# A change to a kernel

A Trainium2 kernel in raw Bass. Each change is traced through the code before it is run; then its result is given, and at the end why.

## The inputs

From the reference program:

~~~python
D_MODEL = 1024
BATCH = 1
SEQ = 512
DEPTH = 2
N_MIXERS = 2
HEAD_DIM = 64
N_HEADS = D_MODEL // HEAD_DIM
N_KV_HEADS = N_HEADS // 4
GROUP = N_HEADS // N_KV_HEADS
Q_DIM = N_HEADS * HEAD_DIM
KV_DIM = N_KV_HEADS * HEAD_DIM
QKV_DIM = Q_DIM + 2 * KV_DIM
WINDOW = 128
BLOCK = 128
ROT_DIM = HEAD_DIM // 4
ROPE_THETA = 500000.0
CONV_CH = D_MODEL
CONV_WIDTH = 31
D_FF = 2816
FFN_RES_WEIGHT = 0.5
NORM_EPS = 1e-6
LN_EPS = 1e-5
N_ATTN_LAYERS = (DEPTH + 1) // 2
N_CONV_LAYERS = DEPTH // 2
kernel_name = "hybrid_swa_sink_conformer_conv_macaron"
_drawn_inputs = setup_inputs
def setup_inputs(seed: int = 0) -> dict:
    key = jax.random.key(seed)
    ks = jax.random.split(key, 20)
    def nrm(k, shape, scale):
        return jax.random.normal(k, shape, jnp.float32) * scale
    na, nc = N_ATTN_LAYERS, N_CONV_LAYERS
    return {
        "x": nrm(ks[0], (BATCH, SEQ, D_MODEL), 1.0),
        "norm_pre": 1.0 + nrm(ks[1], (DEPTH, 3, D_MODEL), 0.05),
        "norm_post": 1.0 + nrm(ks[2], (DEPTH, 3, D_MODEL), 0.05),
        "w_ffn_in": nrm(ks[3], (DEPTH, 2, D_MODEL, 2 * D_FF), D_MODEL ** -0.5),
        "w_ffn_out": nrm(ks[4], (DEPTH, 2, D_FF, D_MODEL), D_FF ** -0.5),
        "attn_w_qkv": nrm(ks[5], (na, D_MODEL, QKV_DIM), D_MODEL ** -0.5),
        "attn_b_qkv": nrm(ks[6], (na, QKV_DIM), 0.02),
        "attn_w_o": nrm(ks[7], (na, Q_DIM, D_MODEL), Q_DIM ** -0.5),
        "attn_b_o": nrm(ks[8], (na, D_MODEL), 0.02),
        "attn_sinks": nrm(ks[9], (na, N_HEADS), 0.5),
        "conv_w_pw1": nrm(ks[10], (nc, D_MODEL, 2 * CONV_CH), D_MODEL ** -0.5),
        "conv_b_pw1": nrm(ks[11], (nc, 2 * CONV_CH), 0.02),
        "conv_w_dw": nrm(ks[12], (nc, CONV_WIDTH, CONV_CH), CONV_WIDTH ** -0.5),
        "conv_b_dw": nrm(ks[13], (nc, CONV_CH), 0.02),
        "conv_ln_g": 1.0 + nrm(ks[14], (nc, CONV_CH), 0.05),
        "conv_ln_b": nrm(ks[15], (nc, CONV_CH), 0.02),
        "conv_w_pw2": nrm(ks[16], (nc, CONV_CH, D_MODEL), CONV_CH ** -0.5),
        "conv_b_pw2": nrm(ks[17], (nc, D_MODEL), 0.02),
    }
def setup_inputs(seed=0):
    import zlib
    import numpy as np
    out = dict(_drawn_inputs(seed))
    spreads = {}
    factors = {'attn_sinks': 3.917, 'conv_b_pw1': 4.851, 'conv_ln_b': 5.182, 'conv_b_pw2': 3.273}
    for name, (base, spread) in spreads.items():
        noise = np.random.default_rng([zlib.crc32(name.encode()), seed]).standard_normal(out[name].shape)
        drawn = base * np.exp(spread * noise) if base else spread * noise
        out[name] = __import__('jax').numpy.asarray(drawn.astype(out[name].dtype))
    for name, factor in factors.items():
        out[name] = (out[name] * factor).astype(out[name].dtype)
    return out
~~~

## The kernel

This version passes the check below. Parts that the changes do not touch are left out, as marked.

~~~python
from contextlib import ExitStack
import numpy as np
import concourse.bass as bass
from concourse import mybir
F32 = mybir.dt.float32
F32R = mybir.dt.float32r
BF16 = mybir.dt.bfloat16
ALU = mybir.AluOpType
ACT = mybir.ActivationFunctionType
AX = mybir.AxisListType
P = 128
D = 1024
T = 512
KD = D // P
# ... lines 15 to 17 left out
HEADS, KV, HD = 16, 4, 64
GROUP = HEADS // KV
ROT, THETA = HD // 4, 500000.0
NB = T // P
CW = 31
RING = 4
BLK = 8
SLOT = BLK * P
EPS, LN_EPS = 1e-6, 1e-5
PH = 4
# ... lines 28 to 33 stand in the diff
NAT = 2
CONVS = KD - NAT
EARLY = 4
SUBS = 6
HALF_WEIGHT = (0, 2, 3, 5)
FFN_SLOTS = 2 * KF + KD * len(FFN_GROUPS)
QKV_SLOTS, DOWN_SLOTS, PW1_SLOTS = 12, KD, 2 * KD
FFN0 = 0
QKV = FFN0 + FFN_SLOTS
# ... lines 43 to 50 left out
for _name, _n in (("pre", SUBS * KD), ("post", SUBS * KD), ("b_qk", 10), ("b_o", KD), ("b_pw1", 2 * KD),
                  ("ln_g", KD), ("ln_b", KD), ("b_pw2", KD),
# ... lines 53 to 55 left out
N_COLS = _at
# ... lines 57 to 59 left out
def build_program(nc, stream, xT, cols_in, rope_c, rope_s, ident_in, ident_b_in, mask_in, mats_in, conv_in,
                  u_dram, z_dram, outT):
    ctx = ExitStack()
    with ctx:
        def sb(name, shape, dt=F32):
            return ctx.enter_context(nc.sbuf_tensor(name, shape, dt))
        def sem(name):
            return ctx.enter_context(nc.semaphore(name))
# ... lines 68 to 74 left out
        G, U = sb("gate_tmp", [P, 2, T]), sb("up_tmp", [P, 2, T])
        ss = sb("sum_sq", [P, T])
        sq = sb("sq_tmp", [P, 2, T])
        r_pre = sb("r_pre", [P, T])
        cols = sb("cols", [P, N_COLS])
        rc, rs = sb("rope_cos", [P, T]), sb("rope_sin", [P, T])
# ... lines 81 to 84 left out
        qT = sb("qT", [P, KD, T])
        kT = sb("kT", [P, 2, T])
# ... lines 87 to 96 left out
        u = [Vf[:, i * T:(i + 1) * T] for i in range(2)]
        al = a_lo[:, :, :].bitcast(F32).rearrange("p a n -> p (a n)")
        ug = al[:, 0:2 * GROUPS * (PAD + NT)].rearrange("p (i g n) -> p i g n", i=2, g=GROUPS)
        conv_c = sb("conv_consts", [P, P + CONVS * GROUPS + NAT * (CW + 1) + P + PH - 1])
        same_q, b_dw = conv_c[:, 0:P], conv_c[:, P:P + CONVS * GROUPS]
        at = P + CONVS * GROUPS
        w_nat = [[conv_c[:, at + c * CW + i:at + c * CW + i + 1] for i in range(CW)] for c in range(NAT)]
        at += NAT * CW
        b_nat = [conv_c[:, at + c:at + c + 1] for c in range(NAT)]
        at += NAT
        phase = [conv_c[:, at + PH - 1 - q:at + PH - 1 - q + P] for q in range(PH)]
# ... lines 108 to 114 stand in the diff
        kf = kT[:, :, :].rearrange("p a n -> p (a n)")
        zg = [z.rearrange("p (g n) -> p g n", g=GROUPS) for z in
              (kf[:, 0:T], kf[:, T:2 * T], rc[:, :], rs[:, :], U[:, 1, :], G[:, 1, :])]
        zsq_sum, *zsq = [z.rearrange("p (g n) -> p g n", g=GROUPS) for z in (G[:, 0, :], U[:, 0, :], ss[:, :])]
        m0, dl, var = sb("mean_early", [P, NT]), sb("mean_rest", [P, NT]), sb("var", [P, NT])
        dl_sq, std = m0, var
        early = sq[:, 0, :].rearrange("p (j n) -> p j n", j=EARLY)
        y = qT
        yv = y[:, :, :].rearrange("p a n -> p (a n)")
        u_nat = [yv[:, NAT * T + c * (CW - 1 + T):NAT * T + (c + 1) * (CW - 1 + T)] for c in range(NAT)]
        nat_acc = [y[:, KD - NAT + c, :] for c in range(NAT)]
# ... lines 126 to 134 stand in the diff
        WO_BANKS = 4, 5
        A_LAST, B_LAST, BCAST_LAST = (6, 7, 0), (1, 2, 3), bank[0]
        OUT_BANKS = 6, 7, 1, 2
        PE_OUT, PE_FULL = len(OUT_BANKS), 2
        gains = [G[:, :, :].rearrange("p a n -> p (a n)")[:, k * P:(k + 1) * P] for k in range(PE_OUT)]
        last_sq = sq[:, 1, :], sq[:, 0, :], U[:, 0, :]
        def keys(n):
            return 2 * P if n else P
# ... lines 143 to 157 left out
        s_evac = sem("slot_evacuated")
# ... lines 159 to 164 left out
        s_bc, s_rpre = sem("rms_broadcast"), sem("r_pre_ready")
# ... lines 166 to 174 left out
        s_mats = [sem(f"tap_matrix_loaded{i}") for i in range(MATS)]
# ... lines 176 to 180 left out
        s_cv, s_zg = sem("group_convolved"), sem("z_groups_ready")
        s_early = sem("early_groups_added")
        s_tap, s_m0bc, s_nat = sem("tap_added"), sem("early_mean_broadcast"), sem("direct_chunk_centred")
        s_nsq, s_nsum = sem("direct_chunk_squared"), sem("direct_chunks_added")
        s_m0mm, s_m0, s_zc = sem("early_mean_summed"), sem("early_mean_ready"), sem("z_centred")
# ... lines 186 to 193 left out
        HALVES = slice(0, T // 2), slice(T // 2, T)
        def col(name, i):
            return cols[:, COLS[name] + i:COLS[name] + i + 1]
        def blk(ring, s, k, width=P):
            return ring[:, s, k * width:(k + 1) * width]
        block = ctx.enter_context(nc.Block())
        @block.sync
        def _(sp):
            PRE = SUBS * KD
            sp.dma_start(cols[:, 0:PRE], cols_in[:, 0:PRE]).then_inc(s_pre, 16)
            for k in range(KD):
                at = slice(k * P, (k + 1) * P)
                sp.dma_start(h[:, k, :], xT[at, :]).then_inc(s_h0[k], 16)
                sp.dma_start(first_raw[:, :, at], stream[0:RING, :, at].rearrange("s p n -> p s n")
                             ).then_inc(s_raw0[k], 16)
                if k == 2:
                    sp.dma_start(cols[:, PRE:], cols_in[:, PRE:]).then_inc(s_cols, 16)
            for s in range(RING):
                sp.dma_start(raw[:, s, :], stream[RING + s, :, :]).then_inc(s_raw[s], 16)
            def load(n, s):
                sp.wait_ge(s_lo, n + (1 - RING))
                sp.dma_start(raw[:, s, :], stream[bass.ds(n, 1), :, :].rearrange("a p n -> p (a n)")
                             ).then_inc(s_raw[s], 16)
            def loads(turn0, turn1):
                with sp.Fori(turn0, turn1) as i:
                    for s in range(RING):
                        load(RING * i + s, s)
# ... lines 221 to 237 stand in the diff
                sp.dma_start(by_groups(z_dram, i), zg[i]).then_inc(s_zd[i % 4], 16)
            def load_y(i):
                sp.wait_ge(s_zd[i % 4], 16 * (i // 4 + 1))
                sp.dma_start(y[:, NAT + i, :], z_dram[i, :, :]).then_inc(s_y[NAT + i], 16)
            conv_turn = (PW1 + 2 * RING) // RING
            loads(2, conv_turn)
            for j in range(KD):
                n = PW1 + 2 * RING + 2 * j
# ... lines 246 to 249 left out
                if j == 0:
                    sp.wait_ge(s_root, 3 * 4 + 1)
                    load_matrices(0)
                if j >= NAT:
                    store_u(j - NAT)
                    load_groups(j - NAT)
            load_matrices(CONVS - 1)
            for i in range(EARLY):
                store_z(i)
            sp.wait_ge(s_nat, NAT)
            for i in range(EARLY):
                load_y(i)
            store_z(4)
            sp.wait_ge(s_sqmm, 1)
# ... lines 264 to 267 left out
            def store(done, first, m, tok):
                sp.wait_ge(done, (SUBS - 1) * KD + m - first + 1)
                sp.dma_start(outT[m * P:(m + 1) * P, tok], h[:, m, tok]).then_inc(s_out, 16)
# ... lines 271 to 274 left out
            sp.wait_ge(s_out, 16 * (KD - PE_FULL + KD - PE_OUT + PE_OUT))
        @block.gpsimd
        def _(pool):
# ... lines 278 to 282 left out
            def swap(c, x):
                half = ROT // 2
                pool.wait_ge(s_qb, c + 1)
                for o in range(0, P, HD):
                    pool.dma_start(swapped[c][o:o + half, :], x[o + half:o + ROT, :]).then_inc(s_swap[c], 16)
                    pool.dma_start(swapped[c][o + half:o + ROT, :], x[o:o + half, :]).then_inc(s_swap[c], 16)
# ... lines 289 to 295 left out
            for i in range(2):
                nc.gpsimd.memset(ug[:, i, :, 0:PAD], 0.0).then_inc(s_zeros, 1)
# ... lines 298 to 301 left out
        def _(pe):
# ... lines 303 to 348 left out
            def four_slots(n0, x, out, hi_ready, lo_ready):
                for k in range(KD - 2):
                    pe.wait_ge(*hi_ready(k))
                    for s in range(RING):
                        if k == 0:
                            pe.wait_ge(s_lo, n0 + s + 1)
                            pe.wait_ge(s_evac, n0 + s - RING + 1)
# ... lines 356 to 366 left out
            def first_four(n0, sub):
# ... lines 368 to 370 left out
                def upper(k, tok):
                    for s in range(RING):
                        if k == 0 and tok == A:
                            pe.wait_ge(s_lo, n0 + s + 1)
                            if s == 0:
                                pe.wait_ge(s_evac0, 2 * sub)
                                pe.wait_ge(s_evac, n0 - RING)
                        for part in range(2):
                            nc.tensor.matmul(bank[FIRST_BANKS[s]][:, tok], w[KD * s + k][part], x_hi[:, k, tok],
                                             start=(k == 0 and tok == A and part == 0), stop=False,
                                             skip_group_check=True)
# ... lines 382 to 384 left out
                for k in range(KD):
# ... lines 386 to 389 left out
                    if k == 4:
                        pe.wait_ge(s_diag, 3 * sub)
                        pe.wait_ge(s_evac, n0)
# ... lines 393 to 429 left out
            def body(n, s):
                pe.wait_ge(s_lo, n + 1)
                pe.wait_ge(s_evac, n + (1 - RING))
# ... lines 433 to 441 left out
            def down_slot(n, s, blocks=KD, ready=None):
                pe.wait_ge(s_lo, n + 1)
                pe.wait_ge(s_evac, n + (1 - RING))
# ... lines 445 to 450 left out
            def last_slot(n, s, blocks=KD):
                pe.wait_ge(s_lo, n + 1)
                pe.wait_ge(s_evac, n + (1 - RING))
# ... lines 454 to 465 left out
            def last_two(n0, sub, blocks=KD):
# ... lines 467 to 473 left out
                pe.wait_ge(s_evac, n0 + 6)
                for i in range(2):
                    s = 2 + i
                    for k in range(blocks):
# ... lines 478 to 483 left out
                        if (i, k) == (1, 0):
                            pe.wait_ge(s_diag, 3 * sub + 2)
                            pe.wait_ge(s_rpre, sub + 1)
# ... lines 487 to 500 left out
            def last_three(n0, blocks):
                A, B = HALVES
                sub = SUBS - 1
                for i in range(3):
                    s = 1 + i
                    pe.wait_ge(s_lo, n0 + 6 + i)
                    if i == 2:
                        pe.wait_ge(s_evac, n0 + 5)
# ... lines 509 to 512 left out
                for i in range(3):
                    s = 1 + i
                    for k in range(blocks):
# ... lines 516 to 523 left out
                        if (i, k) == (1, 1):
                            pe.wait_ge(s_diag, 3 * sub + 2)
                            pe.wait_ge(s_rpre, sub + 1)
                            broadcast(BCAST, range(NB // 2)).then_inc(s_bc, 1)
                    last.then_inc(s_mm, 1)
            def output():
                A, B = HALVES
                sub, done = SUBS - 1, [0, 0]
                def residual(k, tok):
                    nc.tensor.matmul(bank[OUT_BANKS[k]][:, tok], ident[:, :], h[:, k, tok], start=True, stop=False,
                                     skip_group_check=True)
                def gained(k, half):
# ... lines 536 to 539 left out
                    nc.tensor.matmul(bank[OUT_BANKS[k]][:, tok], gains[k], f[:, k, tok], start=False, stop=True,
                                     skip_group_check=True).then_inc(s_sum, 1)
# ... lines 542 to 556 left out
                pe.wait_ge(s_evac, SLOTS)
# ... lines 558 to 574 left out
            def qkv(n0, sub):
# ... lines 576 to 579 left out
                for half in range(2):
                    n, s = n0 + 10 + half, 2 + half
                    pe.wait_ge(s_lo, n + 1)
                    for t in range(NB):
                        if half == 0 and t % 2 == 0:
                            pe.wait_ge(s_evac, n0 + 7 + t // 2)
# ... lines 586 to 597 left out
            def scores(t):
# ... lines 599 to 601 left out
                if t == 0:
                    pe.wait_ge(s_rpre, 2)
                if t == 1:
                    pe.wait_ge(s_evac, QKV + 10)
# ... lines 606 to 618 left out
            def attention():
# ... lines 620 to 628 left out
                def values(t):
# ... lines 630 to 632 left out
                    if t == 0:
                        pe.wait_ge(s_v, 2)
                        pe.wait_ge(s_evac, QKV + QKV_SLOTS)
# ... lines 636 to 666 left out
                        out_product(0, 1)
                    if t == steps - 2:
                        out_product(1, 2)
                    if t == steps - 1:
                        out_product(2, 4)
                values(steps - 1)
                out_product(4, KD)
                for m in range(2, KD - 2):
# ... lines 675 to 694 stand in the diff
                        ins = nc.tensor.matmul(out[:, 0:NT], same_q, src[:, g, :], start=(first and g == 0),
                                               stop=(last and g == GROUPS - 1))
                    return ins
                def sum_early():
                    pe.wait_ge(s_rpre, sub + 1)
                    for j in range(EARLY):
                        pe.wait_ge(s_early, j + 1)
                        last = nc.tensor.matmul(BCAST[:, 0:NT], same_q, early[:, j, :], start=(j == 0),
                                                stop=(j == EARLY - 1))
                    last.then_inc(s_m0mm, 1)
                def sum_rest(j):
                    pe.wait_ge(s_zc, j + 1)
                    sum_groups(BCAST, zg[j], False, j == CONVS - 1).then_inc(s_dlmm, 1)
                def sum_direct(out, src, ready, first):
                    pe.wait_ge(s_nsum, ready)
                    for q in range(PH):
                        ins = nc.tensor.matmul(out[:, 0:NT], phase[q], src[:, q * NT:(q + 1) * NT],
                                               start=(first and q == 0), stop=False)
                    return ins
                def sum_squares(added):
                    if added:
                        pe.wait_ge(s_root, 3 * sub + 1)
                        sum_direct(STAT, nat_sq[0], 2, True)
                        pe.wait_ge(s_zsqadd, CONVS - 2)
                        sum_groups(STAT, zsq_sum, False, False)
                        return
                    pe.wait_ge(s_zsq, CONVS)
                    sum_groups(STAT, zsq[(CONVS - 1) % 2], False, True).then_inc(s_sqmm, 1)
                first_body(n0, sub)
                body(n0 + 6, 2)
                for i in range(EARLY):
                    for n in range(2 * i + 7, 2 * i + 9):
                        body(n0 + n, n % RING)
# ... lines 728 to 744 stand in the diff
                for q in range(PH):
                    ins = nc.tensor.matmul(out[:, q * NT:(q + 1) * NT], ident[:, q:q + 1].broadcast_to([P, P]),
                                           v[:, :], start=True, stop=True)
                return ins
            def layer_norm():
                pe.wait_ge(s_dl, 1)
                spread_phases(bank[6], dl).then_inc(s_lbc, 1)
                keep_warm(6, out=5)
# ... lines 753 to 769 left out
        @block.scalar
        def _(act):
# ... lines 772 to 789 left out
            def keep_r_pre(sub):
                act.wait_ge(s_bc, 3 * sub + 1)
                nc.scalar.activation(r_pre[:, :], BCAST[:, :], ACT.Copy).then_inc(s_rpre, 1)
            def sqrt_table():
                nc.scalar.activation(tiny[:, 0:1], eps[:, 0:1], ACT.Sqrt)
            def pair_steps(n, s, turn, q, chunk, first=False, second=True):
                if not first:
                    next_slot(n, s, turn)
                act.wait_ge(s_evac, n + 1)
# ... lines 799 to 804 left out
            def down(n0, last_of=None):
# ... lines 806 to 812 left out
                for m in range(KD - 3 if final else KD - 2):
# ... lines 814 to 818 left out
                    act.wait_ge(s_evac, n + 1)
# ... lines 820 to 837 left out
            def last_boundary():
# ... lines 839 to 847 left out
                for i in range(3):
                    act.wait_ge(s_evac, SLOTS - 2 + i)
# ... lines 850 to 861 left out
            def boundary(sub, n0):
                root_of(3 * sub + 2, slice(0, NB // 2))
                for k in range(KD):
                    act.wait_ge(s_ha, KD * sub + k + 1)
                    x_part(sub + 1, k, HALVES[0], s_xa)
                    if k == 1:
                        for i in range(2):
                            act.wait_ge(s_evac, n0 - 1 + i)
# ... lines 870 to 901 left out
            def qkv(n0):
                for c in range(QKV_SLOTS):
# ... lines 904 to 906 left out
                    if 1 <= c <= 10:
                        act.wait_ge(s_evac, n)
# ... lines 909 to 916 left out
            def exps(t):
# ... lines 918 to 920 left out
                for b in range(2):
                    for cc in range(2):
                        j = 2 * b + cc
                        nc.scalar.activation(prob[t % 2][:, j, 2 * P - keys(t // 4):],
                                             scored(bank[(4, 0)[t % 2] + b], t // 4)[:, cc, :], ACT.Exp,
                                             bias=neg_m[:, t % 2, j:j + 1], scale=HD ** -0.5,
                                             accum_out=row_sum[:, t % 2, j:j + 1])
                nc.scalar.activation(sink_e[:, t % 2, :], sink_in[:, t % 2, :], ACT.Exp).then_inc(s_exp, 1)
            def attention():
                def copy_blocks(t):
# ... lines 931 to 934 left out
                    nc.scalar.activation(probT[t % 2][:, kb0:, :], pair[:, kb0:, :], ACT.Copy).then_inc(s_tb, 1)
# ... lines 936 to 949 left out
            def conv(n0):
                def square(j):
                    act.wait_ge(s_zc, j + 1)
                    if j >= 3:
                        act.wait_ge(s_zsqadd, j - 2)
                    nc.scalar.activation(zsq[j % 2] if j else zsq_sum, zg[j], ACT.Square).then_inc(s_zsq, 1)
                for j in range(KD):
# ... lines 957 to 960 left out
                    act.wait_ge(s_evac, n + 1)
                    g = G[:, j % 2, :]
                    nc.scalar.activation(g, g, ACT.Sigmoid, bias=col("b_pw1", KD + j)).then_inc(s_sig, 1)
# ... lines 964 to 970 left out
                nc.scalar.activation(std[:, :], var[:, :], ACT.Sqrt, bias=eps[:, 1:2]).then_inc(s_lroot, 1)
                nc.scalar.activation(tiny[:, 1:2], eps[:, 0:1], ACT.Silu)
                for m in range(KD):
                    act.wait_ge(s_z, m + 1)
                    nc.scalar.activation(f[:, m, :].rearrange("p (n q) -> p q n", q=PH),
                                         y[:, m, :].rearrange("p (q n) -> p q n", q=PH), ACT.Silu,
                                         bias=col("ln_b", m), scale=col("ln_g", m)).then_inc(s_zact, 1)
# ... lines 978 to 982 left out
            for k in range(KD):
                at = slice(k * P, (k + 1) * P)
# ... lines 985 to 987 left out
                if k < KD - 1:
                    nc.scalar.activation(w_hi[:, :, at], first_raw[:, :, at], ACT.Copy).then_inc(s_hi0, 1)
                else:
                    for s in range(RING):
                        nc.scalar.activation(w_hi[:, s, at], first_raw[:, s, at], ACT.Copy).then_inc(s_hi, 1)
# ... lines 993 to 1010 left out
        def _(dve):
# ... lines 1012 to 1024 left out
            def invert(count, at=slice(0, NB)):
# ... lines 1026 to 1028 left out
                nc.vector.reciprocal(r_col[:, at], root_col[:, at]).then_inc(s_diag, 1)
# ... lines 1030 to 1034 left out
            def add_h_square(sub, k):
# ... lines 1036 to 1038 left out
                nc.vector.tensor_tensor(f[:, 0, :], f[:, 0, :], f[:, k, :], ALU.add).then_inc(s_hacc, 1)
            def scale_to(dst, out, n, rpre=None):
                dve.wait_ge(s_mm, n + 1)
                if rpre:
                    dve.wait_ge(s_rpre, rpre)
                nc.vector.tensor_tensor(dst, out[:, :], r_pre[:, :], ALU.mult).then_inc(s_evac, 1)
            def pair_steps(n, s, q, chunk, rpre, out, first=False, second=True):
# ... lines 1046 to 1050 left out
                dve.wait_ge(s_evac, n + 2)
# ... lines 1052 to 1064 left out
            def evacuate(n, s, m, how):
                dve.wait_ge(s_mm, n + 1)
                to_f(s, m, how).then_inc(s_evac, 1)
            def add_f_square(sub, m):
# ... lines 1069 to 1071 left out
                nc.vector.tensor_tensor(ss[:, :], ss[:, :], sq[:, m % 2, :], ALU.add).then_inc(s_facc, 1)
# ... lines 1073 to 1077 left out
            def down(n0, how, last_of=None):
# ... lines 1079 to 1093 left out
                if final:
                    add_f_square(sub, 4)
                    for i in range(3):
                        dve.wait_ge(s_mm0, 2 * sub + 1 + i)
                        to_f(A_LAST[i], 5 + i, how, HALVES[0]).then_inc(s_evac0, 1)
                        if i:
                            dve.wait_ge(s_fsq, 10 * sub + 5 + i)
                            dve.wait_ge(s_facc, 7 * sub + 3 + i)
                            nc.vector.tensor_tensor(ss[:, HALVES[0]], ss[:, HALVES[0]], last_sq[i - 1][:, HALVES[0]],
                                                    ALU.add).then_inc(s_facc, 1)
# ... lines 1104 to 1115 left out
            def add_residual(sub, k, tok, done):
                dve.wait_ge(s_dve, chain[0])
                nc.vector.scalar_tensor_tensor(out=h[:, k, tok], in0=f[:, k, tok], scalar=col("post", sub * KD + k),
                                               in1=h[:, k, tok], op0=ALU.mult, op1=ALU.add).then_inc(done, 1)
            def last_boundary():
# ... lines 1121 to 1123 left out
                def last_evacuated(i):
                    dve.wait_ge(s_mm, SLOTS - 2 + i)
                    to_f(B_LAST[i], 5 + i, "add", HALVES[1]).then_inc(s_evac, 1)
# ... lines 1127 to 1147 left out
            def boundary(sub, n0, how):
# ... lines 1149 to 1151 left out
                for k in range(KD):
                    scale_by_rms(k, A, BCAST)
                    add_residual(sub, k, A, s_ha)
                    if k == 1:
                        for i in range(2):
                            dve.wait_ge(s_mm, n0 - 1 + i)
                            to_f(B_BANKS[i], 6 + i, how, B).then_inc(s_evac, 1)
# ... lines 1159 to 1193 left out
            def qkv(n0):
                dve.wait_ge(s_const, CONSTS)
                def rotate(c):
# ... lines 1197 to 1200 left out
                    nc.vector.tensor_tensor(x, U[:, 0, :], U[:, 1, :], ALU.add).then_inc(s_rope, 1)
# ... lines 1202 to 1219 left out
                for t in range(NB):
                    nc.vector.scalar_tensor_tensor(out=V[:, t, :], in0=v_out(t),
                                                   scalar=r_col[:, t:t + 1],
                                                   in1=cols[:, COLS["b_v"]:COLS["b_v"] + 2 * P],
                                                   op0=ALU.mult, op1=ALU.add).then_inc(s_evac if t % 2 else s_v, 1)
# ... lines 1225 to 1240 left out
            def normalise(t):
# ... lines 1242 to 1245 left out
                for j in range(4):
                    at = slice(2 * P - keys(t // 4), 2 * P)
                    ins = nc.vector.tensor_scalar(prob[i][:, j, at], prob[i][:, j, at], den[:, i, j:j + 1], None,
                                                  ALU.mult)
                ins.then_inc(s_p, 1)
            def attention():
                def out_lo(t):
                    n, cp = divmod(t, 4)
                    at = slice(2 * cp, 2 * cp + 2), slice(n * P, (n + 1) * P)
                    dve.wait_ge(s_ohi, t + 1)
                    nc.vector.tensor_tensor(a_lo[:, at[0], at[1]],
                                            bank[2 + t % 2][:, 0:2 * P].rearrange("p (c q) -> p c q", c=2),
                                            a_hi[:, at[0], at[1]].bitcast(F32), ALU.subtract).then_inc(s_o, 1)
# ... lines 1259 to 1268 left out
            def conv(n0):
                def gate(j):
                    dve.wait_ge(s_sig, j + 1)
                    if j < NAT:
                        nc.vector.scalar_tensor_tensor(out=u_nat[j][:, CW - 1:], in0=U[:, j % 2, :],
                                                       scalar=col("b_pw1", j), in1=G[:, j % 2, :],
                                                       op0=ALU.add, op1=ALU.mult).then_inc(s_u, 1)
                        return
                    if j >= NAT + 2:
                        dve.wait_ge(s_ud[j % 2], 16 * ((j - NAT) // 2))
                    nc.vector.scalar_tensor_tensor(out=u[j % 2].rearrange("p (q n) -> p n q", q=PH),
                                                   in0=U[:, j % 2, :].rearrange("p (n q) -> p n q", q=PH),
# ... lines 1281 to 1286 stand in the diff
                                            m0[:, None, :].broadcast_to([P, GROUPS, NT]), ALU.subtract
# ... lines 1288 to 1301 stand in the diff
                                            ALU.subtract).then_inc(s_zc, 1)
                def add_squares(j):
                    dve.wait_ge(s_zsq, j + 1)
                    if j >= 2:
                        dve.wait_ge(s_zsqadd, j - 1)
                    nc.vector.tensor_tensor(zsq_sum, zsq_sum, zsq[j % 2], ALU.add).then_inc(s_zsqadd, 1)
                def taps(k0, count):
                    for k in range(k0, k0 + count):
                        i, c = divmod(k, NAT)
                        if k == 0:
                            dve.wait_ge(s_u, NAT)
                            dve.wait_ge(s_zeros, 4 + NAT)
                        if i == 0:
                            ins = nc.vector.tensor_scalar(nat_acc[c], u_nat[c][:, 0:T], w_nat[c][0], b_nat[c],
                                                          ALU.mult, ALU.add)
                        else:
                            dve.wait_ge(s_tap, k - NAT + 1)
                            ins = nc.vector.scalar_tensor_tensor(out=nat_acc[c], in0=u_nat[c][:, i:i + T],
                                                                 scalar=w_nat[c][i], in1=nat_acc[c],
                                                                 op0=ALU.mult, op1=ALU.add)
                        ins.then_inc(s_tap, 1)
                    return k0 + count
                def direct_centred(c):
                    dve.wait_ge(s_tap, NAT * CW)
                    dve.wait_ge(s_m0bc, 1)
                    nc.vector.tensor_tensor(y[:, c, :].rearrange("p (q n) -> p q n", q=PH),
                                            nat_acc[c].rearrange("p (n q) -> p q n", q=PH),
                                            BCAST.rearrange("p (q n) -> p q n", q=PH), ALU.subtract
                                            ).then_inc(s_nat, 1)
                k = 0
                for j in range(KD):
                    for e in range(2):
# ... lines 1334 to 1345 left out
                        if e == 0 and j >= RING:
                            dve.wait_ge(s_zg, j - RING + 1)
# ... lines 1348 to 1363 left out
                dve.wait_ge(s_nat, NAT)
                nc.vector.tensor_tensor(nat_sum, y[:, 0, :], y[:, 1, :], ALU.add).then_inc(s_nsum, 1)
                bias_less_mean(4)
                dve.wait_ge(s_nsq, NAT)
                nc.vector.tensor_tensor(nat_sq[0], nat_sq[0], nat_sq[1], ALU.add).then_inc(s_nsum, 1)
# ... lines 1369 to 1374 left out
                dve.wait_ge(s_dlmm, 1 + CONVS - EARLY)
                nc.vector.tensor_scalar(dl[:, :], BCAST[:, 0:NT], 1.0 / D, None, ALU.mult).then_inc(s_dl, 1)
# ... lines 1377 to 1405 left out
            for k in range(KD):
                at = slice(k * P, (k + 1) * P)
# ... lines 1408 to 1420 left out
            for sub in HALF_WEIGHT:
                at = cols[:, COLS["post"] + sub * KD:COLS["post"] + (sub + 1) * KD]
# ... lines 1423 to 1443 left out
def down_slots(w):
    k = w.shape[0] // P
    out = np.zeros((KD, P, BLK, P), w.dtype)
    out[:, :, :k] = w.reshape(k, P, KD, P).transpose(2, 1, 0, 3)
    return out.reshape(KD, P, SLOT)
def ffn_slots(w_in, w_out):
    pairs = np.stack([up_slots(w_in[:, :FF]), up_slots(w_in[:, FF:])], 1)
    parts, c = [], 0
    for chunks in FFN_GROUPS:
        parts.append(pairs[c:c + chunks].reshape(2 * chunks, P, SLOT))
        parts.append(down_slots(w_out[c * P:(c + chunks) * P]))
        c += chunks
    return parts
def tables():
    pos = np.arange(T, dtype=np.float32)
    inv = np.float32(THETA) ** (-np.arange(0, ROT, 2, dtype=np.float32) / np.float32(ROT))
    ang = pos[None, :] * inv.astype(np.float32)[:, None]
    rc, rs = np.ones((P, T), np.float32), np.zeros((P, T), np.float32)
    r = ROT // 2
    for o in range(0, P, HD):
        rc[o:o + r] = rc[o + r:o + ROT] = np.cos(ang)
        rs[o:o + r], rs[o + r:o + ROT] = -np.sin(ang), np.sin(ang)
    q, k = np.arange(P)[:, None], np.arange(2 * P)[None, :]
    diff = q + P - k
    band = (diff >= 0) & (diff < P)
    mask = np.repeat(np.where(band, 0.0, -1e30).astype(np.float32)[:, None], 2, 1)
    return rc, rs, np.eye(P, dtype=np.float32), mask
def tap_matrices(w):
    out = np.zeros((KD, GROUPS, GC, PH, SHIFTS, GC, PH), w.dtype)
    c = np.arange(GC)
    w = w.reshape(CW, KD, GROUPS, GC)
    for m in range(SHIFTS):
        for p in range(PH):
            for q in range(PH):
# ... lines 1478 to 1484 stand in the diff
def kernel(x, norm_pre, norm_post, w_ffn_in, w_ffn_out, attn_w_qkv, attn_b_qkv, attn_w_o, attn_b_o, attn_sinks,
           conv_w_pw1, conv_b_pw1, conv_w_dw, conv_b_dw, conv_ln_g, conv_ln_b, conv_w_pw2, conv_b_pw2):
    import concourse.bacc as bacc
    import ml_dtypes
    from concourse.bass_utils import run_bass_kernel_spmd
# ... lines 1490 to 1495 stand in the diff
    qk_cols = np.concatenate([q_dim + np.arange(kv_dim), q_cols])
    w_v = w_qkv[0][:, q_dim + kv_dim:].reshape(2, 4, P, kv_dim).transpose(0, 2, 1, 3).reshape(2, P, SLOT)
    pw1 = np.stack([up_slots(w_pw1[0][:, :D]), up_slots(w_pw1[0][:, D:])], 1).reshape(2 * KD, P, SLOT)
    stream = np.concatenate(
# ... lines 1500 to 1516 stand in the diff
    ins = {"stream": stream, "xT": np.ascontiguousarray(x[0].T), "cols_in": np.ascontiguousarray(col_in),
           "rope_c": rc, "rope_s": rs, "ident_in": ident, "ident_b_in": ident.astype(bf),
           "mask_in": mask.astype(bf), "mats_in": tap_matrices(w_dw.reshape(CW, D))[NAT:],
           "conv_in": np.concatenate([same_q, b_groups[:, NAT * GROUPS:], *direct], 1)}
    nc = bacc.Bacc("TRN2", target_bir_lowering=False, num_devices=1, dynamic_dma_scratch_size=4096)
    args = [nc.dram_tensor(n, a.shape, mybir.dt.from_np(a.dtype), kind="ExternalInput").ap() for n, a in ins.items()]
    out = nc.dram_tensor("outT", (D, T), F32, kind="ExternalOutput").ap()
    scratch = [nc.dram_tensor(n, (KD, P, T), F32).ap() for n in ("u_scratch", "z_scratch")]
    build_program(nc, *args, *scratch, out)
    r = run_bass_kernel_spmd(nc, [ins], core_ids=[0])
    return np.ascontiguousarray(r.results[0]["outT"].T)[None]
~~~

## The check

Each version is built for the chip and then run in the instruction-level simulator with its race detector on. The run must end, and the outputs must be finite and agree with the reference within bounds. A version can fail by a data race, a semaphore race, a deadlock, NaN or inf, wrong values, a read of memory that it has not written, or a refusal by the build. The simulator fills memory that was never written with NaN and refuses most reads of bytes that still belong to an earlier tile.

## Change 1, to the kernel above

~~~diff
--- before.py
+++ after.py
@@ -28,6 +28,8 @@
 NT = T // PH
 GC = P // PH
 GROUPS = P // GC
+HALF = P // 2
+PAIRS = GROUPS // 2
 SHIFTS = (CW - 2 + PH) // PH + 1
 PAD = SHIFTS - 1
 TAPS = SHIFTS * PH
@@ -108,7 +110,7 @@
         extra = sb("tap_matrix", [P, SHIFTS * P])
         spare = extra[:, 0:2 * T]
         swapped = [*(a_lo[:, k, :].bitcast(F32) for k in range(KD)), spare[:, 0:T], spare[:, T:2 * T]]
-        MAT = SHIFTS * P
+        MAT = 2 * SHIFTS * HALF
         extra2 = sb("tap_matrix2", [P, MAT])
         mats = [*(fv[:, i * MAT:(i + 1) * MAT] for i in range(3)), extra[:, :], extra2[:, :]]
         MATS = len(mats)
@@ -126,9 +128,10 @@
         nat_sq, nat_sum = nat_acc, sq[:, 1, :]
         first_raw = qT[:, :, :].rearrange("p a n -> p (a n)").rearrange("p (s n) -> p s n", s=RING)
         warm = U[:, 0, :].bitcast(BF16)
-        bank = [ctx.enter_context(nc.psum_tensor(f"bank{i}", [P, T], F32)) for i in range(6)]
-        pair = ctx.enter_context(nc.psum_tensor("bank67", [P, 2, T], F32))
-        bank += [pair[:, 0, :], pair[:, 1, :]]
+        two_banks = [ctx.enter_context(nc.psum_tensor(f"bank{i}{i + 1}", [P, 2, T], F32)) for i in range(0, 8, 2)]
+        pair = two_banks[3]
+        bank = [two_banks[i // 2][:, i % 2, :] for i in range(8)]
+        conv_out = [two_banks[i] for i in (3, 2, 3, 2, 3, 0)]
         STAT, BCAST, BCAST_B = bank[4], bank[5], bank[0]
         FIRST_BANKS = 6, 7, 2, 3
         A_BANKS, B_BANKS = (6, 7), (0, 1)
@@ -221,17 +224,17 @@
             def by_groups(dram, j):
                 return dram[j, :, :].rearrange("(g c) (q n) -> (c q) g n", g=GROUPS, q=PH)
             def load_matrices(i):
-                for k in range(MATS + GROUPS * (i - 1) if i else 0, min(MATS + GROUPS * i, GROUPS * CONVS)):
+                for k in range(MATS + PAIRS * (i - 1) if i else 0, min(MATS + PAIRS * i, PAIRS * CONVS)):
                     if i:
                         sp.wait_ge(s_cv, k - MATS + 1)
-                    sp.dma_start(mats[k % MATS], mats_in[k // GROUPS, k % GROUPS, :, :]).then_inc(s_mats[k % MATS], 16)
+                    sp.dma_start(mats[k % MATS], mats_in[k // PAIRS, k % PAIRS, :, :]).then_inc(s_mats[k % MATS], 16)
             def store_u(i):
                 sp.wait_ge(s_u, NAT + i + 1)
                 sp.dma_start(u_dram[i, :, :], u[i % 2]).then_inc(s_ud[i % 2], 16)
             def load_groups(i):
                 sp.wait_ge(s_ud[i % 2], 16 * (i // 2 + 1))
                 if i >= 2:
-                    sp.wait_ge(s_cv, GROUPS * (i - 1))
+                    sp.wait_ge(s_cv, PAIRS * (i - 1))
                 sp.dma_start(ug[:, i % 2, :, PAD:], by_groups(u_dram, i)).then_inc(s_ug[i % 2], 16)
             def store_z(i):
                 sp.wait_ge(s_zc, i + 1)
@@ -675,20 +678,28 @@
                     down_slot(WO + m, m % RING)
                 last_two(WO, 1)
             def convolution(n0, sub):
-                def convolve(j, groups=range(GROUPS)):
-                    if 0 in groups:
+                def convolve(j, halves=range(PAIRS)):
+                    if 0 in halves:
                         pe.wait_ge(s_ug[j % 2], 16 * (j // 2 + 1))
                         if j == 0:
                             pe.wait_ge(s_zeros, 4)
+                        if j == 1:
+                            pe.wait_ge(s_rpre, sub + 1)
                         if j >= 2:
-                            pe.wait_ge(s_zg if j - 2 < EARLY else s_zc, j - 1)
-                    for g in groups:
-                        k = GROUPS * j + g
+                            pe.wait_ge(s_zg, j - 1)
+                        if j == CONVS - 1:
+                            pe.wait_ge(s_evac, n0 + 14)
+                    for i in halves:
+                        k = PAIRS * j + i
                         pe.wait_ge(s_mats[k % MATS], 16 * (k // MATS + 1))
                         for m in range(SHIFTS):
-                            last = nc.tensor.matmul(bank[6 + j % 2][:, g * NT:(g + 1) * NT],
-                                                    mats[k % MATS][:, m * P:(m + 1) * P],
-                                                    ug[:, j % 2, g, m:m + NT], start=(m == 0), stop=(m == PAD))
+                            for odd, rows, out in ((0, 0, 0), (0, 1, 1), (1, 0, 1), (1, 1, 0)):
+                                at, to = slice(rows * HALF, (rows + 1) * HALF), slice(out * HALF, (out + 1) * HALF)
+                                block = odd * SHIFTS + m
+                                last = nc.tensor.matmul(conv_out[j][to, odd, i * NT:(i + 1) * NT],
+                                                        mats[k % MATS][at, block * HALF:(block + 1) * HALF],
+                                                        ug[at, j % 2, 2 * i + odd, m:m + NT],
+                                                        start=(m == 0), stop=(m == PAD), skip_group_check=True)
                         last.then_inc(s_cv, 1)
                 def sum_groups(out, src, first, last):
                     for g in range(GROUPS):
@@ -728,17 +739,16 @@
                     convolve(i)
                 body(n0 + 15, 3)
                 sum_early()
-                convolve(4, range(0, 2))
+                convolve(4, range(0, 1))
                 pe.wait_ge(s_m0, 1)
                 spread_phases(BCAST, m0).then_inc(s_m0bc, 1)
-                convolve(4, range(2, 4))
-                convolve(5, range(0, 2))
+                convolve(4, range(1, 2))
+                convolve(5, range(0, 1))
                 pe.wait_ge(s_nat, NAT)
                 sum_direct(BCAST, nat_sum, 1, True).then_inc(s_dlmm, 1)
                 sum_rest(4)
-                convolve(5, range(2, 3))
+                convolve(5, range(1, 2))
                 sum_squares(True)
-                convolve(5, range(3, 4))
                 sum_rest(5)
                 sum_squares(False)
             def spread_phases(out, v):
@@ -1281,6 +1291,10 @@
                                                    scalar=col("b_pw1", j),
                                                    in1=G[:, j % 2, :].rearrange("p (n q) -> p n q", q=PH),
                                                    op0=ALU.add, op1=ALU.mult).then_inc(s_u, 1)
+                def by_pairs(z):
+                    return z.rearrange("p (i odd) n -> p odd i n", odd=2)
+                def convolved(j):
+                    return conv_out[j][:, :, 0:PAIRS * NT].rearrange("p odd (i n) -> p odd i n", i=PAIRS)
                 def bias_less_mean(j):
                     nc.vector.tensor_tensor(zg[j],
                                             b_dw[:, GROUPS * j:GROUPS * (j + 1), None].broadcast_to([P, GROUPS, NT]),
@@ -1288,14 +1302,12 @@
                                             ).then_inc(s_bm, 1)
                 def centred(j):
                     dve.wait_ge(s_bm, j - EARLY + 1)
-                    dve.wait_ge(s_cv, GROUPS * (j + 1))
-                    nc.vector.tensor_tensor(zg[j], bank[6 + j % 2][:, :].rearrange("p (g n) -> p g n", g=GROUPS),
-                                            zg[j], ALU.add).then_inc(s_zc, 1)
+                    dve.wait_ge(s_cv, PAIRS * (j + 1))
+                    nc.vector.tensor_tensor(by_pairs(zg[j]), convolved(j), by_pairs(zg[j]), ALU.add).then_inc(s_zc, 1)
                 def biased(j):
-                    dve.wait_ge(s_cv, GROUPS * (j + 1))
-                    nc.vector.tensor_tensor(zg[j], bank[6 + j % 2][:, :].rearrange("p (g n) -> p g n", g=GROUPS),
-                                            b_dw[:, GROUPS * j:GROUPS * (j + 1), None].broadcast_to([P, GROUPS, NT]),
-                                            ALU.add).then_inc(s_zg, 1)
+                    dve.wait_ge(s_cv, PAIRS * (j + 1))
+                    bias = b_dw[:, GROUPS * j:GROUPS * (j + 1), None].broadcast_to([P, GROUPS, NT])
+                    nc.vector.tensor_tensor(by_pairs(zg[j]), convolved(j), by_pairs(bias), ALU.add).then_inc(s_zg, 1)
                 def centre(j):
                     dve.wait_ge(s_zg, j + 1)
                     nc.vector.tensor_tensor(zg[j], zg[j], m0[:, None, :].broadcast_to([P, GROUPS, NT]),
@@ -1478,7 +1490,13 @@
                 tap = CW - 1 + PH * (m - PAD) + p - q
                 if 0 <= tap < CW:
                     out[:, :, c, p, m, c, q] = w[tap]
-    return out.reshape(KD, GROUPS, P, SHIFTS * P)
+    out = out.reshape(KD, PAIRS, 2, 2, HALF, SHIFTS, 2, HALF)
+    out = np.stack([out[:, :, :, r, :, :, r] for r in range(2)], 2)
+    return out.transpose(0, 1, 2, 4, 3, 5, 6).reshape(KD, PAIRS, P, 2 * SHIFTS * HALF)
+def convolved_order():
+    r = np.arange(D)
+    swapped = (r // P >= NAT) & (r // GC % 2 == 1)
+    return np.where(swapped, r ^ (GC // 2), r)
 def group_tables():
     i = np.arange(P)
     return (i[:, None] % PH == i[None, :] % PH).astype(np.float32)
@@ -1490,6 +1508,7 @@
     given = dict(locals())
     (x, norm_pre, norm_post, w_ffn_in, w_ffn_out, w_qkv, b_qkv, w_o, b_o, sinks, w_pw1, b_pw1, w_dw, b_dw, ln_g, ln_b,
      w_pw2, b_pw2) = (np.asarray(given[n]) for n in kernel.__code__.co_varnames[:kernel.__code__.co_argcount])
+    order = convolved_order()
     heads = [head_of(c // 2, b, c % 2) for c in range(KD) for b in range(2)]
     q_cols = np.concatenate([np.arange(hd * HD, (hd + 1) * HD) for hd in heads])
     q_dim, kv_dim = HEADS * HD, KV * HD
@@ -1500,17 +1519,17 @@
         ffn_slots(w_ffn_in[0, 0], w_ffn_out[0, 0])
         + [up_slots(w_qkv[0][:, qk_cols]), w_v, down_slots(w_o[0][q_cols])]
         + ffn_slots(w_ffn_in[0, 1], w_ffn_out[0, 1]) + ffn_slots(w_ffn_in[1, 0], w_ffn_out[1, 0])
-        + [pw1, down_slots(w_pw2[0])] + ffn_slots(w_ffn_in[1, 1], w_ffn_out[1, 1]))
+        + [pw1, down_slots(w_pw2[0][order])] + ffn_slots(w_ffn_in[1, 1], w_ffn_out[1, 1]))
     def cols(v):
         return v.reshape(-1, P).T
     sink_order = [head_of(cp, b, cc) for cp in range(4) for b in range(2) for cc in range(2)]
     col_in = np.concatenate(
-        [cols(norm_pre), cols(norm_post), cols(b_qkv[0][qk_cols]), cols(b_o), cols(b_pw1), cols(ln_g), cols(ln_b),
+        [cols(norm_pre), cols(norm_post), cols(b_qkv[0][qk_cols]), cols(b_o), cols(b_pw1), cols(ln_g[0][order]), cols(ln_b[0][order]),
          cols(b_pw2),
          np.broadcast_to(sinks[0][sink_order], (P, HEADS)), np.broadcast_to(b_qkv[0][q_dim + kv_dim:], (P, kv_dim))], 1)
     rc, rs, ident, mask = tables()
     same_q = group_tables()
-    b_groups = np.broadcast_to(b_dw.reshape(KD * GROUPS, GC, 1), (KD * GROUPS, GC, PH)).reshape(KD * GROUPS, P).T
+    b_groups = np.broadcast_to(b_dw[0][order].reshape(KD * GROUPS, GC, 1), (KD * GROUPS, GC, PH)).reshape(KD * GROUPS, P).T
     direct = (*(w_dw.reshape(CW, D)[:, c * P:(c + 1) * P].T for c in range(NAT)), cols(b_dw[0])[:, :NAT],
               np.broadcast_to((np.arange(P + PH - 1) % PH == PH - 1).astype(np.float32), (P, P + PH - 1)))
     bf = ml_dtypes.bfloat16
~~~

### Trace

1. The hunks in diff order:
 - Constants: HALF = 64, PAIRS = 2.
 - `MAT` = 2·9·64 = 1152.
 - PSUM: four two-bank tensors. `conv_out` picks tensors 3, 2, 3, 2, 3, 0, which are banks 6/7, 4/5, 6/7, 4/5, 6/7, 0/1.
 - SP: `load_matrices` and `load_groups` count in PAIRS on `s_cv` and `s_mats`.
 - PE `convolve`: new waits on `s_rpre` and `s_evac`, and four 64x64 matmuls per shift.
 - PE tail: the pieces of chunks 4 and 5 are halved.
 - DVE: `by_pairs` and `convolved`, with `biased` and `centred` on the new layout.
 - Host: `tap_matrices` keeps the diagonal halves. `convolved_order` permutes the rows of w_pw2, ln_g, ln_b and b_dw.

2. Matrix sizes. SHIFTS = (31-2+4)//4+1 = 9. The old MAT was 9·128 = 1152 and the new one is also 1152, so the `mats` views keep their extent. The highest block is 1·9+8 = 17 and its columns end at 18·64 = 1152. That is in bounds.

3. Host matrix layout. A row is c·4+p with 32 channels per group, so a half holds 16 channels. The matrix is diagonal in c, so nothing is lost when only equal halves are kept. The reshape gives (KD, pair, odd, r_in, 64, shift, r_out, 64). The stack on axis 2 gives (KD, pair, r, odd, 64, shift, 64), and the transpose gives (KD, pair, r, 64, odd, shift, 64). Partition r·64+row and column (odd·9+m)·64+x match the kernel's slice `mats[...][at, block*HALF:...]`. The local name `block` shadows the outer one only inside `convolve`.

4. Swapped channels. Are odd groups permuted consistently? The tuples (1,0,1) and (1,1,0) put input half 0 at output half 1 and the reverse. `r ^ (GC // 2)` is r ^ 16 for odd groups of chunks ≥ 2. The bias, gain, ln bias and w_pw2 rows all take `order`. The mean sums use `same_q`, which depends on i % 4 only, and a shift of 64 partitions keeps that. The direct chunks have an identity order. The values are consistent.

5. Accumulation bits. At m = 0 each of the four matmuls has start=True. The Trainium skill's PSUM page says that such a matmul clears bits over the bank times the written quadrants. The four go to (bank even, low), (bank even, high), (bank odd, high) and (bank odd, low), which are four disjoint regions. The second pair i = 1 starts after all nine shifts of i = 0, so no open sum is lost. Different row tiles never share a bank × quadrant inside one convolve: even-low takes row half 0, even-high half 1, odd-high half 0, odd-low half 1. The measured collision needs one bank × quadrant, so none is shown here.

6. Matrix ring. There are 12 matrices in 5 slots. `load_matrices(0)` takes k = 0..4. i = 1 takes 5 and 6, with waits `s_cv` ≥ 1 and 2. i = 4 takes range(11, 12) and waits for 7. i = 5 is empty. The highest wait of call i is 2i, which convolve(i-1) supplies, so no cycle appears. PE waits for 16·(k//5+1): k = 11 wants 48 on slot 1, the third load of that slot (k = 1, 6, 11). The calls between the first and last sit in left-out lines.
 `load_groups(i)` waits for 2(i-1), the end of convolve(i-2), which last read `ug[:, i % 2]`.

7. DVE operands. `convolved(j)` is [P, 2, 2, 128] across two banks of one tensor. `by_pairs(zg[j])` has the same shape, with g = 2i+odd. It matches the matmul's `ug[at, j % 2, 2*i + odd, ...]`. There is one PSUM input and the output is in SBUF, so each operand is legal. `biased` and `centred` wait for 2(j+1), the complete convolve(j).

8. Banks 6/7 for j = 0, 2, 4. The first four slots use banks 6, 7, 2, 3. Body n0+8 waits for `s_evac` ≥ n0+5 before convolve(0), so banks 6 and 7 have been evacuated. For j = 2 the wait is `s_zg` ≥ 1 (biased(0) has read), and for j = 4 it is `s_zg` ≥ 3 (biased(2) has read). These are ordered.

9. Banks 0/1 for j = 5. `pe.wait_ge(s_evac, n0 + 14)` covers slots up to n0+13. The body's output choice is in left-out lines. If the bank follows s, the last users of banks 0 and 1 are slots n0+12 and n0+13, and both are covered.

10. Banks 4/5 for j = 1. These are STAT and BCAST. The r_pre copy reads BCAST on ScalarE, then increments `s_rpre`, and the new wait for sub+1 precedes convolve(1). j = 3 waits for `s_zg` ≥ 2, so biased(1) has read. Entry into the two banks is ordered.

11. Leaving banks 4/5 after j = 3. The next PE writer of bank 5 is `sum_early`: `nc.tensor.matmul(BCAST[:, 0:NT], same_q, early[:, j, :], start=(j == 0), ...)`. BCAST columns 0:128 are exactly `conv_out[3][:, 1, 0:NT]`, the odd group of pair 0. Its reader is biased(3) on DVE, which increments `s_zg` to 4. What makes the first matmul wait for that read?
 - `pe.wait_ge(s_rpre, sub + 1)` was met long before.
 - At j = 0, `pe.wait_ge(s_early, j + 1)` asks for 1 only. Early sum 0 is made from chunk 0. The visible DVE line `if e == 0 and j >= RING: dve.wait_ge(s_zg, j - RING + 1)` asks for `s_zg` ≥ 1 at j = 4, 2 at j = 5, 3 at j = 6 and 4 at j = 7. The early sums therefore come one per chunk, and only the fourth implies biased(3).
 - The PE sequence is body n0+14, convolve(3), body n0+15, sum_early. Body n0+15 waits for `s_evac` ≥ n0+12, which covers chunk 5's slots (n0+10 and n0+11), and for `s_lo` ≥ n0+16, a weight slot that can be split once slot n0+11 has been multiplied. Neither needs biased(3).
 - `s_zg` ≥ 4 is waited for by PE only at convolve(5), which comes after sum_early.

12. Does the semaphore value of `s_early` hide an order? biased(3) cannot run before `s_cv` ≥ 8, the end of convolve(3). Early sum 0 needs only `s_zg` ≥ 1. The counts allow `s_early` = 1 with biased(3) not yet started, so the start=True matmul at j = 0 is unordered with it. The matmuls for j = 1 and 2 are no better. In the earlier version convolve(3) wrote bank 7, so `sum_early` could not meet it. The exact place of `biased` in the DVE loop is left out, but it must follow convolve(3). No visible wait carries it back to PE before the first write.
 In time, body n0+15 may give DVE room to finish the read, so values may come out right. Order by luck is still a race. The pair is a PE write and a VectorE read in one bank, all quadrants, also in the same bytes.

13. Remaining places. `spread_phases(BCAST, m0)` follows `s_m0`, which follows all four early sums and so biased(3). STAT is written by `sum_squares(True)` after `s_nsum` and `s_zsqadd`, later than biased(3). `sum_direct(BCAST, ...)` waits for `s_nat` ≥ 2, after the direct chunks read BCAST. `spread_phases(bank[6], dl)` waits for `s_dl`, after every `s_zc`. All are ordered.

14. Weighing. The arithmetic, layout, counts and bit clearing close. One fault stands: the first `sum_early` matmul into bank 5 has no wait for biased(3)'s read of convolve(3)'s result. The race detector is expected to report this unordered pair. The remaining doubt is a left-out DVE or `s_lo` line that would order it by chance.

Verdict before the run: it fails with a data race (chance of passing: 13 in 100).

### Result

The version failed with a data race.

~~~text
PsumBankConflict: PSUM bank conflict (core 0): DVE READ(bank45) and the earlier PE WRITE(bank45) both use PSUM bank 5, partitions 0-31, and nothing orders them: the earlier instruction is PE instruction #6728 and engine DVE is only synchronized with PE instructions through #6701.
Prior Instruction I-5803 :  PE Matmult wait:S[early_groups_added]>=3 out=[dt.float32@bank45_set+512:[[1024, 128], [1, 128]]] in=[dt.float32@sq_tmp_set+256:[[1024, 128], [1, 128]], dt.float32@conv_consts_set:[[347, 128], [1, 128]]] start_tensor_calc=False stop_tensor_calc=False tile_size=(128, 128) tile_position=(0, 0) 
Current Instruction I-12195 : DVE TensorTensor wait:S[group_convolved]>=8 out=[dt.float32@rope_sin_set:[[512, 128], [128, 2], [256, 2], [1, 128]]] in=[dt.float32@bank45_set:[[1024, 128], [512, 2], [1, 256]], dt.float32@conv_consts_set+140:[[347, 128], [1, 2], [2, 2], [0, 128]]] op=AluOpType.add  update:S[z_groups_ready]++1
~~~

## Trying a fix

Step 11 found it: the PE write waiting for early_groups_added>=3 is `sum_early` at j = 2 in bank 5; the DVE read waiting for group_convolved>=8 is biased(3). PE must wait for `s_zg` ≥ 4 before j = 0, the first write there.

~~~diff
--- before.py
+++ after.py
@@ -708,4 +708,5 @@
                     return ins
                 def sum_early():
+                    pe.wait_ge(s_zg, EARLY)
                     pe.wait_ge(s_rpre, sub + 1)
                     for j in range(EARLY):
~~~

The fourth `s_zg` increment comes from biased(3), so every write of `sum_early` to bank 5 now follows its read. A new deadlock is unlikely: the wait for `s_early` ≥ 4 inside `sum_early` already needs `s_zg` ≥ 4, and the only increment in `sum_early` is `s_m0mm`, on the last matmul. The risk left is a later fault in banks 0/1, 4/5 or 6/7 that the stop hid. Chance of passing: 86 in 100.

The patched version passed the check.

The run confirms that the added wait closes the reported race and brings no deadlock; the patched version was not run on a chip. The argument that the fourth early sum already needs `s_zg` ≥ 4 rests on left-out DVE lines: the wait at `j == 7` is printed, the place of the early sums is not. The patch cures the fault and keeps the whole change. It gives up the chance to start the first three `sum_early` matmuls before `biased(3)` has read. The kept `s_rpre` wait is now redundant, since `convolve` makes it at `j == 1`. No other printed place needs mending.

## Why change 1 failed

A bank handed from one use to another needs its next write ordered after the latest read, directly or through other waits; a count met for an earlier occupant orders nothing newer. The rule comes from PSUM being shared by bank. Before the change no convolution used bank 5, so `sum_early` had only the r_pre copy to wait for, which `s_rpre` covered.

A chip could be harmed, depending on timing (not run). The Trainium skill's PSUM page says that a TensorE write meeting a VectorE read in one bank and quadrant raises `PSUM_COLLISION`. Even without overlap in time, the `start=True` matmul can replace the sums before they are read.

The trace in hindsight. The forecast before the run was right, by the real cause. Step 11 decided it by asking what holds bank 5 until `biased(3)` has read, and step 12 already counted the matmuls for j = 1 and 2 as unordered. Step 14 names the first matmul; the message names the third.

One step is false in a detail. Step 6: "The highest wait of call i is 2i" fails for i = 4, where the only load, k = 11, waits for 7, as the same step says.

Steps 8, 9 and 12 leaned on left-out bank choices and DVE placement. The message bears out step 12: `biased(3)` is unordered with the matmul at j = 2. The patched version closes steps 8 and 9 for the checker, together with the half-tile matmuls and the channel order of steps 3 to 5.

To carry over. When a change moves a matmul output to banks that another accumulation also uses, check that the next write to each bank is ordered after the new reader's last read, by that reader's own semaphore or by one that is raised only after the read. A wait that only covers the old occupant is not enough.
